# A change to a kernel

A Trainium2 kernel in raw Bass. Each change is traced through the code before it is run; then its result is given, and at the end why.

## The inputs

From the reference program:

~~~python
D_MODEL = 1024
BATCH = 1
SEQ = 256
DEPTH = 1
N_META = 16
CHUNK = 128
META_PAD = (-N_META) % CHUNK
RET_HEADS = 8
RET_DK = 64
RET_DV = 128
RET_QK_W = RET_HEADS * RET_DK
RET_V_W = RET_HEADS * RET_DV
MLA_HEADS = 8
MLA_Q_RANK = 384
MLA_KV_RANK = 256
MLA_NOPE = 64
MLA_ROPE = 32
MLA_DV = 64
MLA_QK = MLA_NOPE + MLA_ROPE
D_FF = ((-(-8 * D_MODEL // 3) + 255) // 256) * 256
ROPE_BASE = 10000.0
RMS_EPS = 1e-6
GN_EPS = 1e-5
SPLIT_SIZES = (RET_QK_W, RET_QK_W, RET_V_W, RET_V_W, MLA_Q_RANK, MLA_KV_RANK, MLA_ROPE, D_MODEL, D_MODEL)
SPLIT_IDX = tuple(int(s) for s in np.cumsum(SPLIT_SIZES)[:-1])
D_IN = int(sum(SPLIT_SIZES))
DEPTH_2 = 2
N_EVEN = (DEPTH_2 + 1) // 2
N_ODD = DEPTH_2 // 2
MIX_W = D_MODEL
A_WIDTH = MIX_W // 2
A_GROUPS = 8
A_GDIM = A_WIDTH // A_GROUPS
B_WIDTH = MIX_W // 2
B_HEADS = 8
B_HDIM = B_WIDTH // B_HEADS
QBLOCK = 128
C_HEADS = 4
C_V = MIX_W // C_HEADS
C_QK = C_V // 2
C_CHUNK = 128
CONV_W = 4
D_FF_2 = 4 * D_MODEL
EPS = 1e-6
def setup_inputs(seed=0):
    out = dict(first_inputs(seed))
    for name, value in second_inputs(seed + 1).items():
        if name != "x":
            out[name + "_2"] = value
    return out
def setup_inputs(seed=0):
    import zlib
    import numpy as np
    out = dict(_drawn_inputs(seed))
    spreads = {}
    factors = {'norm_mix_w': 2.985,
     'ret_gn_w': 6.405,
     'mla_q_norm_w': 8.0,
     'mla_kv_norm_w': 8.0,
     'norm_ffn_w': 3.245,
     'sg_ln_g_2': 3.972,
     'sg_ln_b_2': 8.0,
     'sb_q_norm_g_2': 5.48,
     'sb_k_norm_g_2': 5.459,
     'od_conv_b_2': 8.0,
     'od_i_b_2': 64.0,
     'od_out_norm_g_2': 3.643}
    for name, (base, spread) in spreads.items():
        noise = np.random.default_rng([zlib.crc32(name.encode()), seed]).standard_normal(out[name].shape)
        drawn = base * np.exp(spread * noise) if base else spread * noise
        out[name] = jnp.asarray(drawn.astype(out[name].dtype))
    for name, factor in factors.items():
        out[name] = (out[name] * factor).astype(out[name].dtype)
    return out
~~~

## The kernel

This version passes the check below. Parts that the changes do not touch are left out, as marked.

~~~python
from contextlib import ExitStack
import concourse.bass as bass
from concourse import mybir
F32 = mybir.dt.float32
F32R = mybir.dt.float32r
ALU = mybir.AluOpType
ACT = mybir.ActivationFunctionType
AX_X = mybir.AxisListType.X
P = 128
D = 1024
KT = D // P
S = 256
META = 16
L = S + META
HEADS = 8
D_FF, D_MLP = 2816, 4096
# ... lines 17 to 45 left out
for _name, _w in (("norm_mix", 8), ("gn", 8), ("q_norm", 3), ("kv_norm", 2), ("ffn", 8), ("final", 8),
# ... lines 47 to 51 left out
REGION = {"f1": 3136, "f2": 2176, "f3": 2112, "f4": 2112, "f5": 2048, "f6": 2304}
class Lane:
    def __init__(self, engine, sems, step):
        self.engine, self.sems, self.step = engine, sems, step
# ... lines 56 to 59 left out
    def post(self, ins, name):
        ins.then_inc(self.sems[name], 1)
        self.here[name] = self.here.get(name, 0) + 1
        self.engine.wait_ge(self.sems[name], self.value(name))
    def run(self, ins):
        self.post(ins, self.step)
    def enter(self, i, per):
        self.flush()
        self.i, self.per = i, per
# ... lines 69 to 84 left out
def at(f, n, i):
    return f(n) if i is None else i * (f(n + RING) - f(n)) + f(n)
def plan_chunks(w):
    chunks, index = [], {}
    def add(name, *parts):
        index[name] = len(chunks)
        chunks.append(parts)
    def cols(ap, c0, width, kt=KT):
        v = ap.rearrange("(k p) n -> p k n", p=P)
        return (lambda m: v[:, :, c0:c0 + width]), kt, width
    def stripe(name, ap, c0, n, width=256, kt=KT):
        for j in range(n):
            add(f"{name}{j}", cols(ap, c0 + j * width, width, kt))
# ... lines 98 to 101 left out
    add("c0", cols(w_in, 3072, 256))
    add("c1", cols(w_in, 3328, 256))
    add("c2", cols(w_in, 3584, 160))
# ... lines 105 to 107 left out
    add("uk", cols(w["w_uk"][0], 0, 512, 2))
    add("uv", cols(w["w_uv"][0], 0, 512, 2))
# ... lines 110 to 113 left out
    def hidden_stream(tag, n, up, down):
        for k in range(n):
            add(f"{tag}A{k}", *up(k))
            if k >= 1:
                add(f"{tag}B{k - 1}", *down(k - 1))
        add(f"{tag}B{n - 1}", *down(n - 1))
    def up_cols(ap, width):
        v = ap.rearrange("(k p) n -> p k n", p=P)
        return lambda k: ((lambda c: v[:, :, bass.ds(c * width, width)]), KT, width, k)
# ... lines 123 to 125 left out
    gate, upp = up_cols(w["w_ffn_gate"][0], 128), up_cols(w["w_ffn_up"][0], 128)
    half = w["w_ffn_down"][0]
    ffn_down = down_rows(half, 1)
    hidden_stream("ffn", D_FF // P, lambda k: (gate(k), upp(k)), lambda k: (ffn_down(k),))
# ... lines 130 to 132 left out
    for j in (2, 3, 0, 1):
        add(f"za{j}", cols(ev, 256 * j, 256))
# ... lines 135 to 139 left out
    add("gates", cols(od, 3072, 8))
    for j, c in enumerate(QK_ORDER):
        add(f"qk{c}", cols(od, 256 * c, 256))
        add(f"ov{j}", cols(od, 1024 + 256 * j, 256))
# ... lines 144 to 148 left out
def build(nc, w, params, consts, late, ln_gb, out):
# ... lines 150 to 157 left out
    with ExitStack() as ctx:
        def sb(name, shape, dt=F32):
            return ctx.enter_context(nc.sbuf_tensor(name, shape, dt))
        sems = Sems(lambda name: ctx.enter_context(nc.semaphore(name)))
# ... lines 162 to 164 left out
        x_all = sb("x_all", [P, KT, L])
        x2 = x_all[:, :, META:L]
        u = sb("u", [P, 2, KT, L], F32R)
        v_all = sb("v", [P, 2, KT, S + APART], F32R)
# ... lines 169 to 175 left out
        proj = ctx.enter_context(nc.psum_tensor("proj", [P, 4, 512], F32))
# ... lines 177 to 187 left out
        def f(name, a, *dims):
            n = 1
            for d in dims:
                n *= d
            ap = reg[name][:, a:a + n]
            if len(dims) == 1:
                return ap
            if len(dims) == 2:
                return ap.rearrange("p (a b) -> p a b", a=dims[0])
            return ap.rearrange("p (a b c) -> p a b c", a=dims[0], b=dims[1])
        def W(part, n, off, kt, cols):
            t = (whi, wlo)[part]
            return t[:, n % RING, off:off + kt * cols].rearrange("p (k n) -> p k n", k=kt)
# ... lines 201 to 225 left out
        x_tok = f("f1", 0, 3, D)
        warm = f("f3", 0, P)
        sq = f("f2", 0, KT, L)
# ... lines 229 to 231 left out
        rv_tok, rv_meta = f("f1", 0, 2, D), f("f1", 2 * D, 2, P)
# ... lines 233 to 242 left out
        dec_pairs = [f("f6", 6 * S, 2, REACH), free.rearrange("p (a t) -> p a t", a=2), f("f1", 2304, 2, REACH)]
# ... lines 244 to 248 left out
        q_all = f("f1", 0, 8, S)
# ... lines 250 to 253 left out
        prob = f("f1", 2048, 2, 2, L)
# ... lines 255 to 268 left out
        FFN = dict(tag="ffn", n=D_FF // P, kt=1, k0=0)
        M0 = dict(tag="m0", n=D_MLP // 256, kt=2, k0=D_FF // P)
        M1 = dict(tag="m1", n=D_MLP // 256, kt=2, k0=D_FF // P + D_MLP // 256)
        loop_first = {d["tag"]: index[d["tag"] + "A0"] for d in (FFN, M0, M1)}
        loop_last = [index[f"{d['tag']}B{d['n'] - 1}"] for d in (FFN, M0, M1)]
        in_loop = set()
        for d in (FFN, M0, M1):
# ... lines 276 to 285 left out
        bank_turn = {tag: (order[g - 1] + 1) % 2 for tag, g in loop_first.items()}
# ... lines 287 to 290 left out
        def _(sp):
            def load(n, i=None):
                if n >= RING:
                    sp.wait_ge(sems["lo_ready"], at(lambda m: m - RING + 1, n, i))
# ... lines 295 to 329 left out
            for d, tag in ((FFN, "ffn"), (M0, "m0"), (M1, "m1")):
# ... lines 331 to 333 left out
                if tag == "ffn":
# ... lines 335 to 338 left out
                if tag == "ffn":
# ... lines 340 to 348 left out
        def _(pe):
            mm = nc.tensor.matmul
            def split_mm(o, w_of, x_of, kt, first=True, last=True, skip=False, gate=None):
                ins = None
                for k in range(kt):
                    if gate:
                        gate(k)
                    for j, (a, b) in enumerate(((0, 0), (0, 1), (1, 0))):
                        ins = mm(o, w_of(a, k), x_of(b, k), start=first and k == 0 and j == 0,
                                 stop=last and k == kt - 1 and j == 2, skip_group_check=skip)
                return ins
            def split_wide(bank, w_of, x_of, kt, gate=None):
                for k in range(kt):
                    if gate:
                        gate(k)
                    mm(bank[:, 0:S], w_of(1, k), x_of(0, k), start=k == 0, stop=False, skip_group_check=True)
                    ins = mm(bank, w_of(0, k), x_of(slice(0, 2), k), start=False, stop=k == kt - 1, skip_group_check=True)
                return ins
            def read_out(name):
                pe.wait_ge(sems["proj_free"], order[index.get(name, name)] + 1)
            def begin(n):
                if not isinstance(n, str):
                    pe.wait_ge(sems["lo_ready"], n + 1)
# ... lines 372 to 375 left out
            def finish(ins):
                ins.then_inc(sems["chunk_used"], 1)
            def by_pair(norm_no, **sums):
                def gate(k):
# ... lines 380 to 385 left out
                return gate
            def project(name, blocks=2, src=u, t0=0, t=L, kt=KT, width=256, m=P, step=P, off=0, gate=None, between=None):
                n = index[name]
                _, b = begin(n)
                for j in range(blocks):
                    ins = split_mm(proj[0:m, b + j, 0:t],
                                   lambda a, k: W(a, n, off, kt, width)[:, k, j * step:j * step + m],
                                   lambda a, k: src[:, a, k, t0:t0 + t], kt, gate=gate if j == 0 else None)
# ... lines 394 to 396 left out
            def project_tokens(name, width=256, gate=None):
                n = index[name]
                _, b = begin(n)
                for j in range(2):
                    ins = split_mm(proj[:, b + j, 0:width],
                                   lambda a, k: u[:, a, k, META + j * P:META + (j + 1) * P],
                                   lambda a, k: W(a, n, 0, KT, width)[:, k, :], KT, gate=gate if j == 0 else None)
                finish(ins)
            def square_pair(c, norm_no, tokens=S, second=False):
                pe.wait_ge(sems["sq_ready"], 4 * norm_no + c + 1)
                for k in (2 * c, 2 * c + 1):
                    weights = gains_and_eps[:, k:k + 1].to_broadcast([P, P]) if second else C("ones")
                    ins = mm(aux[:, 0, 0:tokens], weights, sq_of(tokens)[:, k, :], start=k == 0, stop=k == KT - 1,
# ... lines 410 to 422 left out
            def by_half(norm_no):
                def gate(k):
# ... lines 425 to 428 left out
                return gate
            def first_sums():
                for k in range(KT):
                    ins = mm(aux[:, 1, 0:S], C("ones"), sq_of(S)[:, k, :], start=k == 0, stop=k == KT - 1)
# ... lines 433 to 438 left out
            def sq_of(tokens):
                return sq if tokens == L else f("f2", 0, KT, S)
# ... lines 441 to 444 left out
            for k in range(KT):
# ... lines 446 to 453 left out
            for k0 in (0, 4):
                if k0:
                    pe.wait_ge(sems["lo_ready"], 1)
                for j in range(2):
                    for k in range(k0, k0 + 4, 2):
                        if j == 0:
                            pe.wait_ge(sems["u_ready"], k // 2 + 1)
                        ins = split_mm(proj[:, j, 0:S], lambda a, q: W(a, 0, 0, KT, 256)[:, k + q, j * P:(j + 1) * P],
                                       lambda a, q: u[:, a, k + q, META:L], 2, first=k == 0, last=k == 6, skip=True)
            finish(ins)
            pe.wait_ge(sems["x_ready"], KT)
            pe.wait_ge(sems["sq_ready"], 4)
            for k in range(KT):
# ... lines 467 to 473 left out
            project("rq1", t0=META, t=S, gate=token_sums)
# ... lines 475 to 507 left out
            split_mm(proj[:, b, 0:S], lambda a, k: W(a, n, 0, KT, 256)[:, k, 0:P], lambda a, k: u[:, a, k, META:L], KT)
            finish(split_mm(proj[:, b + 1, 0:L], lambda a, k: W(a, n, 0, KT, 256)[:, k, P:2 * P], lambda a, k: u[:, a, k, :], KT))
            n2 = index["c2"]
            _, b = begin(n2)
            split_mm(proj[:, b, 0:L], lambda a, k: W(a, n2, 0, KT, 160)[:, k, 0:P], lambda a, k: u[:, a, k, :], KT)
            finish(split_mm(proj[0:96, b + 1, 0:L], lambda a, k: W(a, n2, 0, KT, 160)[:, k, 64:160], lambda a, k: u[:, a, k, :], KT))
# ... lines 514 to 561 left out
            def query_chunk(j):
                n = index[f"uq{j}"]
                pe.wait_ge(sems["lo_ready"], n + 1)
                read_out(f"gm{2 + j}")
                b = 2 * j
                for q in range(2):
                    ins = split_mm(proj[:, b, q * S:(q + 1) * S],
                                   lambda a, k: W(a, n, 0, 3, 384)[:, k, q * P:(q + 1) * P],
                                   lambda a, k: v[:, a, k, :], 3)
                finish(split_mm(proj[:, b + 1, 0:S], lambda a, k: W(a, n, 0, 3, 384)[:, k, 256:384],
                                lambda a, k: v[:, a, k, :], 3))
            def keys():
                n = index["uk"]
                for c in range(4):
                    if c % 2 == 0:
                        b = begin("uk2" if c else n)[1]
                    ins = split_mm(proj[:, b + c % 2, 0:L], lambda a, k: W(a, n, 0, 2, 512)[:, k, c * P:(c + 1) * P],
# ... lines 579 to 582 left out
            def values(b, o):
                n = index["uv"]
                t, m = KEY_BLOCKS[b]
                return split_mm(o, lambda a, k: ckv_split(a, k)[:, t:t + m], lambda a, k: W(a, n, 0, 2, 512)[:, k, :], 2)
# ... lines 587 to 596 left out
            for h in range(HEADS):
                quarter, turn = slice(32 * (h % 4), 32 * (h % 4) + 32), h // 4
                ins = mm(aux[quarter, 0, 0:S], C("pick1")[:, 1 - turn:33 - turn], d_sq[:, h, :], start=turn == 0, stop=turn == 1,
# ... lines 600 to 636 left out
            def half_chunk(name, j):
                n = index[name]
                tokens, t0 = (u, META) if name[0] == "g" else (v, 0)
                if j == 0:
                    pe.wait_ge(sems["lo_ready"], n + 1)
# ... lines 642 to 647 left out
                ins = split_mm(proj[:, order[n] % 2, j * S:(j + 1) * S], lambda a, k: W(a, n, 0, KT, 256)[:, k, j * P:(j + 1) * P],
                               lambda a, k: tokens[:, a, k, t0:t0 + S], KT, gate=rows_ready if name == "ro0" and j == 0 else None)
# ... lines 650 to 667 left out
            pe.wait_ge(sems["lo_ready"], index["uv"] + 1)
# ... lines 669 to 683 left out
                half_chunk(first, 1)
                mla_values(a)
                if a == 0:
                    pe.wait_ge(sems["gn_factor"], 1)
                    spread_pair(0)
                if a == 1:
                    spread_pair(2)
                    spread_pair(3)
                half_chunk(second, 0)
                half_chunk(second, 1)
                if a == 0:
                    spread_pair(1)
            for c in range(2):
                n = index[f"mo{c}"]
                _, b = begin(n)
                pe.wait_ge(sems["y_mla_ready"], 4)
                for j in range(4):
                    ins = split_mm(proj[:, b + j // 2, (j % 2) * S:(j % 2 + 1) * S],
                                   lambda a, k: W(a, n, 0, 4, 512)[:, k, j * P:(j + 1) * P],
                                   lambda a, k: u[:, a, k, META:L], 4)
                    if j == 1:
                        ins.then_inc(sems["mo_half"], 1)
                finish(ins)
            def project_late(names, cuts, ready, per=2):
                for k0, k1 in zip((0,) + cuts, cuts + (KT,)):
                    for name in names:
                        n = index[name]
                        b = begin(n)[1] if k0 == 0 else 2 * (order[n] % 2)
                        for j in range(2):
                            for k in range(k0, k1, 2):
                                if name == names[0] and j == 0:
                                    pe.wait_ge(sems[ready], k // per + 1)
                                ins = split_mm(proj[:, b + j, 0:S],
                                               lambda a, q: W(a, n, 0, KT, 256)[:, k + q, j * P:(j + 1) * P],
                                               lambda a, q: v[:, a, k + q, :], 2, first=k == 0, last=k == 6, skip=True)
                        if k1 == KT:
                            finish(ins)
            project_late(["wo0"], (6,), "merged_ready")
            for c in range(1, 4):
                project(f"wo{c}", src=v, t=S)
            def hidden_layer(d, norm_no):
                tag, n_h, kt, k0 = d["tag"], d["n"], d["kt"], d["k0"]
                g = loop_first[tag]
                turn = bank_turn[tag]
                def up(n, k, i=None, gate=None, between=None):
                    pe.wait_ge(sems["lo_ready"], at(lambda m: m + 1, n, i))
                    if k0 + k >= 2:
                        pe.wait_ge(sems["hidden_val"], k0 + k - 1 if i is None else i * 2 + (k0 + k - 1))
# ... lines 732 to 739 stand in the diff
                        if between and j == 0:
                            between()
                    finish(ins)
                def down(n, k, i=None, first=False, last=False):
                    pe.wait_ge(sems["lo_ready"], at(lambda m: m + 1, n, i))
                    pe.wait_ge(sems["hidden_ready"], k0 + k + 1 if i is None else i * 2 + (k0 + k + 1))
                    for q in range(kt):
                        for j in range(8):
                            ins = None
                            for s, (a, b) in enumerate(((0, 0), (0, 1), (1, 0))):
                                ins = mm(aux[:, j // 2, (j % 2) * S:(j % 2 + 1) * S],
                                         W(a, n, 0, kt, D)[:, q, j * P:(j + 1) * P], v[:, b, 2 * (k % 2) + q, :],
                                         start=first and q == 0 and s == 0 and j % 2 == 0,
                                         stop=last and q == kt - 1 and s == 2, skip_group_check=True)
                            if last and q == kt - 1 and j in (1, 3, 5):
                                ins.then_inc(sems["down_bank"], 1)
                    finish(ins)
                def turn_residual():
                    for k in range(KT):
                        for b in range(2):
                            mm(aux[:, 2 * b + k // 4, (k % 4) * P:(k % 4 + 1) * P], x2[:, k, b * P:(b + 1) * P], C("ident"),
                               start=k % 4 == 0, stop=False, skip_group_check=True)
                def down_tokens(n, k, i=None, last=False):
                    pe.wait_ge(sems["lo_ready"], at(lambda m: m + 1, n, i))
                    pe.wait_ge(sems["hidden_ready"], k0 + k + 1 if i is None else i * 2 + (k0 + k + 1))
                    for c in range(4):
                        for q in range(kt):
                            for s, (a, b) in enumerate(((0, 0), (0, 1), (1, 0))):
                                ins = mm(aux[:, c, :], v[:, b, 2 * (k % 2) + q, c // 2 * P:(c // 2 + 1) * P],
                                         W(a, n, 0, kt, D)[:, q, c % 2 * 512:(c % 2 + 1) * 512], start=False,
                                         stop=last and q == kt - 1 and s == 2, skip_group_check=True)
                        if last and c < 3:
                            ins.then_inc(sems["down_bank"], 1)
                    finish(ins)
                pe.wait_ge(sems["proj_free"], order[g - 1])
                up(g, 0, gate=by_half(norm_no), between=lambda: whole_sum(norm_no))
                pe.wait_ge(sems["proj_free"], order[g - 1] + 1)
                up(g + 1, 1)
                pe.wait_ge(sems["rms_ready"], norm_no + 1)
                if tag == "m1":
                    turn_residual()
                    down_tokens(g + 2, 0)
                else:
                    down(g + 2, 0, first=True)
                add_down = down_tokens if tag == "m1" else down
                with pe.Fori(0, (n_h - 2) // 2) as i:
                    up(g + 3, 2, i)
                    add_down(g + 4, 1, i)
                    up(g + 5, 3, i)
# ... lines 789 to 791 left out
            pe.wait_ge(sems["hidden_val"], M0["k0"])
            project("sq0", t0=META, t=S, gate=by_pair(2, second=True))
# ... lines 794 to 831 left out
            def sb_suffix(a):
                pe.wait_ge(sems["sb_soft"], a + 1)
                soft = f("f1", 768 * a, 2, 384)
# ... lines 835 to 839 left out
            def sb_values(a):
                pe.wait_ge(sems["sb_attn"], a + 1)
                attn = f("f1", 768 * a, 2, 384)
# ... lines 843 to 885 left out
            for k0 in (0, 4):
                for j in range(2):
                    for k in range(k0, k0 + 4, 2):
# ... lines 889 to 894 left out
                        ins = split_mm(proj[:, b + j, 0:S], lambda a, q: W(a, n, 0, KT, 256)[:, k + q, j * P:(j + 1) * P],
# ... lines 896 to 899 left out
            hidden_layer(M0, 3)
            pe.wait_ge(sems["hidden_val"], M1["k0"])
            project_tokens("gates", 8, gate=by_pair(4))
# ... lines 903 to 981 left out
        def _(eng):
# ... lines 983 to 985 left out
            def split(n, i=None):
                eng.wait_ge(sems[f"raw_landed{n % RING}"], at(lambda m: landed[m], n, i))
                if n >= RING:
                    eng.wait_ge(sems["chunk_used"], at(lambda m: m - RING + 1, n, i))
                wd = width_of(n)
                if n in query_chunks:
                    hi, src = by_kind(whi[:, n % RING, 0:wd]), by_head(raw[:, n % RING, 0:wd])
                    A.run(act(hi[0], src[0], ACT.Copy))
                    A.post(act(hi[1], src[1], ACT.Copy), "hi_ready")
                    return
                A.post(act(whi[:, n % RING, 0:wd], raw[:, n % RING, 0:wd], ACT.Copy), "hi_ready")
# ... lines 997 to 1011 left out
            def scaled(k):
                eng.wait_ge(sems["x_turned"], k + 1)
                A.post(act(u[:, 0, k, :], turned(k), ACT.Copy, scale=V("norm_mix", k)), "u_hi")
# ... lines 1015 to 1017 left out
            A.post(act(whi[:, 0, 0:1024], raw[:, 0, 0:1024], ACT.Copy), "first_left_hi")
            for k in range(4, KT):
                scaled(k)
            eng.wait_ge(sems["raw_landed0"], 16)
            A.post(act(whi[:, 0, 1024:2048], raw[:, 0, 1024:2048], ACT.Copy), "hi_ready")
# ... lines 1023 to 1029 left out
            A.post(act(r_all[:, 0, :], aux[:, 0, 0:L], ACT.Copy), "parts_kept")
# ... lines 1031 to 1052 left out
            def low_norm(b):
# ... lines 1054 to 1056 left out
                for j in range(3):
                    A.post(act(v[:, 0, j, :], acq[:, j, :], ACT.Copy, scale=V("q_norm", j)), "low_hi")
                for j in range(2):
                    A.post(act(ckv_split(0, j), ackv[:, j, :], ACT.Copy, scale=V("kv_norm", j)), "low_hi")
# ... lines 1061 to 1085 left out
            def gate(j):
# ... lines 1087 to 1099 left out
            def y_ret_hi(e):
                eng.wait_ge(sems["chunk_used"], index["uv"] + 1)
                read_out("sp3" if e else "sp1")
                heads = slice(4 * e, 4 * e + 4)
                A.post(act(v[:, 0, heads, :], rg[:, heads], ACT.Copy, scale=0.5), "y_ret_hi")
            def mla_factor(a):
                eng.wait_ge(sems["inv_spread"], a + 1)
                A.post(act(o_mla(a), aux[:, 2, 0:S], ACT.Copy), "inv_kept")
            def y_mla_hi(a):
                eng.wait_ge(sems["chunk_used"], index["gr3"] + 1)
                eng.wait_ge(sems["o_mla_ready"], a + 1)
                A.post(act(u[:, 0, a, META:L], o_mla(a), ACT.Copy), "y_mla_hi")
            def query_part(j):
                n = index[f"uq{j}"]
                eng.wait_ge(sems["chunk_used"], n + 1)
                pb = 2 * j
                A.run(act(q_rope[:, j, :], proj[:, pb + 1, 0:S], ACT.Copy))
                for e in range(2):
                    half = slice(64 * e, 64 * e + 64)
                    ins = act(q_pairs[0:64, e, 2 * j:2 * j + 2, :], proj[half, pb, :].rearrange("p (a t) -> p a t", a=2), ACT.Copy)
# ... lines 1120 to 1134 left out
            eng.wait_ge(sems["chunk_used"], index["uv"] + 1)
            A.post(act(v_tok[0:META, 2, :], aux[0:META, 2, :], ACT.Copy, scale=low_tok[0:META, 2:3]), "v_tok_ready")
            for b in range(2):
                ins = act(v_tok[:, b, :], proj[:, b, :], ACT.Copy, scale=low_tok[:, b:b + 1])
                A.post(ins, "v_tok_ready")
            mla_exp(1)
            for a in range(4):
# ... lines 1142 to 1146 left out
                if a < 2:
                    gate(2 * a)
# ... lines 1149 to 1151 left out
                pump(second - 1)
                if a < 2:
                    gate(2 * a + 1)
                if a == 0:
                    y_ret_hi(0)
                if a == 2:
                    y_mla_hi(0)
                    y_mla_hi(1)
                if a == 3:
                    y_mla_hi(2)
            y_mla_hi(3)
            pump(index["ro3"])
            for j in range(4):
                eng.wait_ge(sems["merged"], j + 1)
                A.post(act(v[:, 0, 2 * j:2 * j + 2, :], yr[:, 2 * j:2 * j + 2], ACT.Copy, scale=0.5), "merged_hi")
                if j == 0:
                    pump(index["mo0"])
            pump(index["mo1"])
            def norm(source, gain, norm_no, eps_ap=eps):
                for c in range(4):
                    if isinstance(source, str):
                        if c == 3:
                            table_for(ACT.Sqrt)
                        pump(index[f"{source}{min(c + 1, 3)}"])
                        read_out(f"{source}{c}")
                    else:
                        eng.wait_ge(sems["x_new"], 4 * source + c + 1)
                    pair = x2[:, 2 * c:2 * c + 2, :]
                    for k in (2 * c, 2 * c + 1):
                        A.post(act(u[:, 0, k, META:L], x2[:, k, :], ACT.Copy, scale=gain(k)), "u_hi")
                    ins = act(f("f2", 0, KT, S)[:, 2 * c:2 * c + 2, :], pair, ACT.Square)
                    A.post(ins, "sq_ready")
                if not isinstance(source, str):
                    pump(loop_last[source] - 1)
                if isinstance(source, str):
                    eng.wait_ge(sems["sum_parts"], norm_no // 2 + 2)
                    A.post(act(r_all[:, 0, 0:S], aux[:, 0, 0:S], ACT.Copy), "parts_kept")
                eng.wait_ge(sems["sumsq"], norm_no + 1)
                scale = 1.0 / 32 / D if isinstance(source, str) else 1.0 / D
                root(aux[:, 0, 0:S], r_all[:, 0, 0:S], scale, eps_ap, "root_ready")
            def hidden_layer(d):
                tag, n_h, k0 = d["tag"], d["n"], d["k0"]
                g = loop_first[tag]
                def step(n, k, i=None):
                    if i is not None:
                        split(n + AHEAD, i)
                    elif k != n_h - 1:
                        pump(n)
# ... lines 1200 to 1209 stand in the diff
                    if tag == "ffn":
                        eng.wait_ge(sems["ffn_gate_scaled"], kk(1))
                        A.post(act(proj[:, 2 * ((k + bank_turn[tag]) % 2), 0:S], f("f1", 0, S), ACT.Tanh, scale=0.5), "ffn_gate_tanh")
                        eng.wait_ge(sems["hidden_val"], kk(1))
                        buffer_free()
                        A.post(act(v[:, 0, 2 * (k % 2), :], f("f1", 256, S), ACT.Copy), "hidden_hi")
                    else:
                        eng.wait_ge(sems["hidden_val"], kk(1))
                        buffer_free()
                        A.post(act(v[:, 0, 2 * (k % 2):2 * (k % 2) + 2, :], f("f1", 512, 2, S), ACT.Copy), "hidden_hi")
# ... lines 1220 to 1226 stand in the diff
                    step(g + 4, None, i)
                A.leave(turns)
                done[0] += 4 * turns
                pump(g + 2 * n_h - 3)
                step(g + 2 * n_h - 3, n_h - 1)
            norm("wo", lambda k: V("ffn", k), 1)
            pump(loop_first["ffn"])
            table_for(ACT.Tanh)
            hidden_layer(FFN)
            table_for(ACT.Sqrt)
            norm(0, lambda k: both_gains[:, k:k + 1], 2, eps_ap=eps_sq)
            eng.wait_ge(sems["first_sums"], 1)
            root(aux[:, 1, 0:S], r_all[:, 1, 0:S], 1.0 / D, eps, "first_root")
            for j, name in enumerate(("sq", "sk")):
                pump(index[f"{name}0"])
                pump(index[f"{name}1"])
                read_out(f"{name}1")
                A.post(act(f("f2", 1024 * j, 4, S), f("f1", 1024 * j, 4, S), ACT.Square), "sb_sq_ready")
            pump(index["za2"])
            eng.wait_ge(sems["sb_sumsq"], 1)
            A.post(act(rows16, aux[:, 0, 0:S], ACT.Sqrt, bias=eps, scale=1.0 / 64), "sb_root")
            table_for(ACT.Gelu_apprx_tanh)
            pump(index["za3"])
            def sb_exp_abs(a):
                soft = f("f1", 768 * a, 2, 384)
                eng.wait_ge(sems["sb_scores"], a + 1)
                A.run(act(soft, sb_z(a), ACT.Abs))
                A.run(act(soft, soft, ACT.Exp, scale=-1.0))
            def sb_log(a):
                soft = f("f1", 768 * a, 2, 384)
                A.post(act(soft, soft, ACT.Ln, bias=one), "sb_log")
            def sb_attn(a):
                eng.wait_ge(sems["sb_suffix"], a + 1)
                A.post(act(f("f1", 768 * a, 2, 384), sb_z(a), ACT.Exp), "sb_attn")
            za = f("f4", 0, 2, D)
            read_out("za3")
            A.post(act(za[:, :, 512:1024], za[:, :, 512:1024], ACT.Gelu_apprx_tanh), "gelu_ready")
            table_for(ACT.Exp)
            pump(index["za0"])
            sb_exp_abs(0)
            sb_exp_abs(1)
            sb_log(0)
            sb_log(1)
            table_for(ACT.Sqrt)
            pump(index["za1"])
            eng.wait_ge(sems["vg_centred"], 1)
            for b in range(2):
                A.run(act(f("f2", 1536, 512), f("f5", 1024, 2, 512)[:, b, :], ACT.Square, accum_out=stat[:, 2 + b:3 + b]))
# ... lines 1275 to 1291 left out
            A.post(act(v[:, 0, 0:4, :], proj[:, pb:pb + 2, :].rearrange("p a (b t) -> p (a b) t", b=2), ACT.Copy), "y_even_hi")
            sb_attn(2)
            sb_attn(3)
            for a in range(2):
                eng.wait_ge(sems["sb_out"], a + 1)
                bank = proj[:, 2 * (order["yb"] % 2) + a, :].rearrange("p (b t) -> p b t", b=2)
                A.post(act(v[:, 0, 4 + 2 * a:6 + 2 * a, :], bank, ACT.Copy), "y_even_hi")
            norm("eo", lambda k: V("mlp2", k), 3)
            hidden_layer(M0)
# ... lines 1301 to 1311 left out
            ow_all, em_all = f("f6", 0, 1536), f("f1", 2072, 4, S)
# ... lines 1313 to 1316 left out
            def conv_first(j):
                c = QK_ORDER[j]
                read_out(f"qk{c}")
                for k in (2 * c, 2 * c + 1):
                    A.post(act(conv_out[:, k, :], f("f1", 0, 8, S + 3)[:, k, 0:S], ACT.Identity, bias=V("conv_b", k), scale=V("conv_w", k)),
# ... lines 1322 to 1345 left out
            def o_squares(h):
                eng.wait_ge(sems["o_num"], h + 1)
                for k in (2 * h, 2 * h + 1):
                    A.run(act(f("f1", 0, 8, S)[:, k, :], aux[:, 3, (k % 2) * S:(k % 2 + 1) * S], ACT.Copy, scale=V("on", k)))
# ... lines 1350 to 1357 left out
            def y_hi(h):
                eng.wait_ge(sems["y_odd_val"], h + 1)
                A.post(act(v[:, 0, 2 * h:2 * h + 2, :], f("f1", 0, 8, S)[:, 2 * h:2 * h + 2, :], ACT.Copy, scale=0.5), "y_odd_hi")
# ... lines 1361 to 1388 left out
            for b in range(2):
                eng.wait_ge(sems["down_bank"], 3 * 2 + 2 * b + 1)
                A.post(act(f("f4", 1024 * b, 512), aux[:, 2 * b, :], ACT.Copy), "left_ready")
# ... lines 1392 to 1399 left out
        def _(eng):
            ve = nc.vector
            B = Lane(eng, sems, "dve_step")
            done = [0]
            free = [0]
            def tt(o, a, b, op):
                return ve.tensor_tensor(o, a, b, op)
# ... lines 1407 to 1410 left out
            def split(n, i=None):
                eng.wait_ge(sems["hi_ready"], at(lambda m: m + 1, n, i))
                wd = width_of(n)
                s = n % RING
                if n in query_chunks:
                    lo, src, hi = by_kind(wlo[:, s, 0:wd]), by_head(raw[:, s, 0:wd]), by_kind(hi32(whi[:, s, 0:wd]))
                    B.run(tt(lo[0], src[0], hi[0], ALU.subtract))
                    B.post(tt(lo[1], src[1], hi[1], ALU.subtract), "lo_ready")
                    return
                B.post(tt(wlo[:, s, 0:wd], raw[:, s, 0:wd], whi[:, s, 0:wd].bitcast(F32), ALU.subtract), "lo_ready")
# ... lines 1421 to 1424 left out
            def arrive(name, urgent=False):
# ... lines 1426 to 1428 left out
                eng.wait_ge(sems["chunk_used"], n + 1)
# ... lines 1430 to 1466 left out
            for k in range(4, KT):
                first_lo(k)
            eng.wait_ge(sems["hi_ready"], 1)
            B.post(tt(wlo[:, 0, 1024:2048], raw[:, 0, 1024:2048], hi32(whi[:, 0, 1024:2048]), ALU.subtract), "lo_ready")
            done[0] = 1
            for k in range(4, KT):
                keep(k)
            B.run(tt(both_gains, par[:, PAR_COLS["final"][0]:PAR_COLS["final"][0] + KT],
                     par[:, PAR_COLS["mix2"][0]:PAR_COLS["mix2"][0] + KT], ALU.mult))
            final_gains = par[:, PAR_COLS["final"][0]:PAR_COLS["final"][0] + KT]
            B.run(tt(gains_and_eps, final_gains, final_gains, ALU.mult))
            B.run(ts(gains_and_eps, gains_and_eps, EPS, ALU.add))
# ... lines 1479 to 1493 left out
            B.post(tt(q_ret, q_ret, preq, ALU.add), "q_roped")
# ... lines 1495 to 1506 left out
            B.post(tt(k_ret, k_ret, prek, ALU.add), "k_roped")
# ... lines 1508 to 1528 left out
            B.post(tt(krr, krr, akr[64:96, :], ALU.add), "kr_roped")
# ... lines 1530 to 1555 left out
            for h in range(HEADS):
# ... lines 1557 to 1560 left out
                if h < 4:
# ... lines 1562 to 1565 left out
                    freed(stt(g2, proj[:, pb:pb + 2, 0:S], 1.0, g2, ALU.add, ALU.mult))
# ... lines 1567 to 1576 left out
            def key_part(half):
                if half == 0:
                    eng.wait_ge(sems["first_keys"], 1)
                else:
                    eng.wait_ge(sems["chunk_used"], index["uk"] + 1)
# ... lines 1582 to 1601 left out
            def rope_part(i):
                part = slice(32 * i, 32 * i + 32)
                B.post(tt(q_quads[64:96, i], q_turn[part], q_cos[part], ALU.add), "q_mla_roped")
# ... lines 1605 to 1622 left out
            def gated_part(j):
# ... lines 1624 to 1627 left out
                freed(stt(y2, y2, 1.0, src, ALU.add, ALU.mult))
# ... lines 1629 to 1684 left out
            def merge(j):
                n = index[f"mo{j // 2}"]
                if j % 2:
                    eng.wait_ge(sems["chunk_used"], n + 1)
# ... lines 1689 to 1692 left out
                ins = stt(th_m[:, pair], th_m[:, pair], 1.0, bank, ALU.add, ALU.mult)
                (freed if j % 2 else B.run)(ins)
                B.post(tt(yr[:, pair], yr[:, pair], th_m[:, pair], ALU.add), "merged")
# ... lines 1696 to 1698 left out
                B.post(stt(v[:, 1, pair, :], yr[:, pair], 0.5, hi32(v[:, 0, pair, :]), ALU.mult, ALU.subtract), "merged_ready")
            merge(0)
            pump(index["mo1"] - 2)
            merge(1)
            merged_lo(0)
            merge(2)
            merged_lo(1)
            merged_lo(2)
            merge(3)
            merged_lo(3)
            pump(index["mo0"])
            pump(index["mo1"])
            def add_blocks(name, gain, norm_no):
                for c in range(4):
                    b = arrive(f"{name}{c}")
                    t = x2[:, 2 * c:2 * c + 2, :]
                    freed(tt(t, t, proj[:, b:b + 2, 0:S], ALU.add))
                    pump(index[f"{name}{min(c + 1, 3)}"])
                    lo_pair(c, gain, norm_no)
            def add_late(name, gain, norm_no):
                for c in range(4):
                    b = arrive(f"{name}{c}", urgent=True)
                    t = x2[:, 2 * c:2 * c + 2, :]
                    freed(tt(t, t, proj[:, b:b + 2, 0:S], ALU.add))
                    if c == 0:
                        continue
                    pump(index[f"{name}{c}"])
                    if c == 1:
                        lo_pair(0, gain, norm_no)
                    lo_pair(c, gain, norm_no)
            rms, half_rms = r_all[:, 0, 0:S], r_all[:, 1, 0:S]
            def token_factors(no):
                eng.wait_ge(sems["r_turned"], no)
                B.post(ve.tensor_copy(r_tok, aux[:, 0, 0:2]), "r_tok_ready")
            def norm_scale(norm_no):
                eng.wait_ge(sems["root_ready"], norm_no + 3)
                B.post(ve.reciprocal(rms, rms), "rms_ready")
            def hidden_layer(d, no, gain=None, norm_no=None):
                tag, n_h, k0 = d["tag"], d["n"], d["k0"]
                g = loop_first[tag]
                def step(n, k, i=None):
                    if i is not None:
                        split(n + AHEAD, i)
                    elif k != n_h - 1:
                        pump(n)
                    if k is None:
                        return
                    kk = (lambda c: k0 + k + c if i is None else i * 2 + (k0 + k + c))
# ... lines 1747 to 1755 stand in the diff
                        eng.wait_ge(sems["hidden_hi"], kk(1))
# ... lines 1757 to 1763 stand in the diff
                        eng.wait_ge(sems["hidden_hi"], kk(1))
                        B.post(tt(v[:, 1, slot:slot + 2, :], hid, hi32(v[:, 0, slot:slot + 2, :]), ALU.subtract), "hidden_ready")
                if tag == "ffn":
                    B.run(ts(half_rms, rms, 0.5, ALU.mult))
# ... lines 1768 to 1774 stand in the diff
                    step(g + 3, 2, i)
                    step(g + 4, None, i)
                B.leave(turns)
                done[0] += 4 * turns
                pump(g + 2 * n_h - 3)
                step(g + 2 * n_h - 3, n_h - 1)
                for c in range(4 if gain else 0):
                    if c < 3:
                        eng.wait_ge(sems["down_bank"], 3 * no + c + 1)
                    else:
                        eng.wait_ge(sems["chunk_used"], g + 2 * n_h)
                    pair = x2[:, 2 * c:2 * c + 2, :]
                    B.post(tt(pair, pair, auxh[:, 2 * c:2 * c + 2, :], ALU.add), "x_new")
                    if gain and c:
                        lo_pair(c - 1, gain, norm_no)
                if gain:
                    lo_pair(3, gain, norm_no)
                    pump(loop_last[no] - 1)
            add_blocks("wo", lambda k: V("ffn", k), 1)
            norm_scale(1)
            hidden_layer(FFN, 0, lambda k: both_gains[:, k:k + 1], 2)
            rf = r_all[:, 1, 0:S]
            norm_scale(2)
            pre = (f("f1", 0, 4, S), f("f1", 1024, 4, S))
            fin = (f("f3", 0, 4, S), f("f3", 1024, 4, S))
            B.run(ts(qg8, V("sb_q"), 0.125, ALU.mult))
            def qk_raw(j, c, urgent=False):
                b = arrive(f"{'sq' if j == 0 else 'sk'}{c}", urgent=urgent)
                freed(tt(pre[j][:, 2 * c:2 * c + 2, :], proj[:, b:b + 2, 0:S], bc(rms, 2), ALU.mult))
            def final_scale(k0, k1):
                for k in range(k0, k1):
                    B.run(stt(x2[:, k, :], x2[:, k, :], V("final", k), rf, ALU.mult, ALU.mult))
            qk_raw(0, 0, urgent=True)
            eng.wait_ge(sems["late_in"], 16)
            B.run(ve.reduce_sum(small[:, 54:58], C("ident").rearrange("p (g c) -> p c g", g=4)[:, 0:4], AX_X))
            B.run(ve.tensor_copy(f("f5", 0, 4, 64), small[:, 54:58][:, :, None].to_broadcast([P, 4, 64])))
            B.run(ve.tensor_copy(ident_r, C("ident")))
            B.run(ts(mask_r, LC("mask_strict")[:, 0:P], 1.0, ALU.subtract, MASKED, ALU.mult))
            qk_raw(0, 1)
            eng.wait_ge(sems["first_root"], 1)
            B.run(ve.reciprocal(rf, rf))
            final_scale(0, 2)
            qk_raw(1, 0)
            token_factors(1)
            final_scale(2, 6)
            qk_raw(1, 1)
            def per_token(name, dst, width=256, urgent=False):
                b = arrive(name, urgent)
# ... lines 1823 to 1843 left out
            def sb_soft(a):
                soft = f("f1", 768 * a, 2, 384)
                eng.wait_ge(sems["sb_log"], a + 1)
                B.post(stt(soft, sb_z(a), 0.0, soft, ALU.max, ALU.add), "sb_soft")
# ... lines 1848 to 1863 left out
            B.post(tt(vg, vg, bc(ln[:, 1, :], 2), ALU.add), "vg_ready")
# ... lines 1865 to 1871 left out
            for g in range(8):
                c = slice(g * 64, (g + 1) * 64)
                m = proj[:, pb + g // 4, (g % 4) * P:(g % 4 + 1) * P].rearrange("p (b c) -> p b c", b=2)
                ins = stt(vg[:, :, c], m, V("sg_b", g), za[:, :, c], ALU.add, ALU.mult)
# ... lines 1876 to 1891 left out
            hidden_layer(M0, 1, lambda k: V("mix2", 8 + k), 4)
# ... lines 1893 to 1901 left out
            B.post(tt(ga, ga, bc(par[:, ib:ib + 8], 2), ALU.add), "gates_raw")
            rows, cum, ones_row = f("f6", 1536, 3, S), f("f6", 1280, S), f("f6", 1024, S)
            conv_in, conv_out = f("f1", 0, 8, S + 3), f("f3", 0, 8, S)
            def qk_part(c):
                b = arrive(f"qk{c}", urgent=True)
                freed(tt(conv_in[:, 2 * c:2 * c + 2, 3:S + 3], proj[:, b:b + 2, 0:S], bc(rms, 2), ALU.mult))
# ... lines 1908 to 1915 left out
            def row_sums():
                eng.wait_ge(sems["gates_turned"], 1)
                B.run(ve.tensor_copy(rows[:, 1, :], aux[:, 2, 0:S]))
                B.run(ve.tensor_tensor_scan(cum, ones_row, rows[:, 1, :], 0.0, ALU.mult, ALU.add))
                B.run(tt(rows[:, 0, :], aux[:, 1, 0:S], cum, ALU.subtract))
                B.run(ve.tensor_tensor_scan(rows[:, 1, :], rows[:, 0, :], rows[:, 0, :], 0.0, ALU.max, ALU.max))
                B.post(tt(rows[:, 2, :], cum, rows[:, 1, :], ALU.add), "rows_ready")
            def conv(c):
                for k in (2 * c, 2 * c + 1):
                    o = conv_out[:, k, :]
                    eng.wait_ge(sems["conv_first"], 2 * QK_ORDER.index(c) + k % 2 + 1)
                    for q in range(1, 4):
                        if q > 1:
                            B.run(ins)
                        ins = stt(o, conv_in[:, k, q:q + S], V("conv_w", 8 * q + k), o, ALU.mult, ALU.add)
# ... lines 1931 to 1933 left out
            def conv_silu(c):
                t = conv_out[:, 2 * c:2 * c + 2, :]
                eng.wait_ge(sems["conv_tanh"], QK_ORDER.index(c) + 1)
                B.post(stt(t, f("f2", 0, 8, S)[:, 2 * c:2 * c + 2, :], 1.0, t, ALU.add, ALU.mult), "conv_done")
            ov, osd_of = f("f5", 0, 2, D), lambda h: f("f6", 1536 + 384 * (h % 2), 384)
            ow = lambda h: f("f6", 384 * h, 384)
            oh, og = f("f1", 0, 8, S), f("f4", 0, 8, S)
# ... lines 1941 to 1943 left out
            def og_part(h):
                b = arrive(f"og{h}", urgent=True)
                freed(tt(og[:, 2 * h:2 * h + 2, :], proj[:, b:b + 2, 0:S], bc(rms, 2), ALU.mult))
# ... lines 1947 to 1951 left out
            def o_denominator(h):
                eng.wait_ge(sems["o_den"], h + 1)
                B.run(stt(dmax, aux[:, 2, 0:S], -1.0, f("f1", 2072, 4, S)[:, h, :], ALU.mult, ALU.max))
                B.run(tt(dmax, aux[:, 2, 0:S], dmax, ALU.max))
                B.post(stt(dmax, dmax, EPS, dmax, ALU.mult, ALU.mult), "o_max")
            def o_mean(h):
                eng.wait_ge(sems["o_sum"], h + 1)
                B.post(stt(mean, aux[:, h % 2, 0:S], 1.0 / 256, dmax, ALU.mult, ALU.add), "o_mean")
# ... lines 1960 to 1964 left out
            def y_value(h):
                t = oh[:, 2 * h:2 * h + 2, :]
                eng.wait_ge(sems["gate_tanh"], 13 + h)
                B.post(stt(t, og[:, 2 * h:2 * h + 2, :], 1.0, t, ALU.add, ALU.mult), "y_odd_val")
# ... lines 1969 to 2040 left out
            eng.wait_ge(sems["chunk_used"], len(chunks))
# ... lines 2042 to 2071 left out
def packed_vectors(a):
# ... lines 2073 to 2080 left out
    parts = {"norm_mix": col(a["norm_mix_w"]), "gn": col(a["ret_gn_w"]), "q_norm": col(a["mla_q_norm_w"]),
             "kv_norm": col(a["mla_kv_norm_w"]), "ffn": col(a["norm_ffn_w"]), "final": col(a["norm_final_w"]),
# ... lines 2083 to 2113 left out
~~~

## The check

Each version is built for the chip and then run in the instruction-level simulator with its race detector on. The run must end, and the outputs must be finite and agree with the reference within bounds. A version can fail by a data race, a semaphore race, a deadlock, NaN or inf, wrong values, a read of memory that it has not written, or a refusal by the build. The simulator fills memory that was never written with NaN and refuses most reads of bytes that still belong to an earlier tile. The race detector takes semaphore waits and drains, with what follows from them, as order. Queue order serves between TensorE's matmuls and transposes, except in the row-tile case below; on another engine it does not order a compute instruction's write after an earlier compute instruction's read, whatever the distance. It also counts as data races, when nothing orders them, two engines on one PSUM bank and 32-partition quadrant, reads included; two matmuls from different row tiles of one tiling mode into one bank and quadrant; and two Pool instructions in which different Q7 cores both read or both write the same 16 partitions, the cores being counted from each operand's start partition. A wait on an engine's compute instruction covers its earlier compute instructions. Most reads of SBUF or PSUM bytes last written under another tensor's name are refused, padding included.

## Change 1, to the kernel above

~~~diff
--- before.py
+++ after.py
@@ -732,8 +732,8 @@
                     for j in range(2):
                         first_gate = gate if j == 0 else None
                         if tag == "ffn":
-                            ins = split_mm(proj[:, 2 * ((k + turn) % 2) + j, 0:S], lambda a, q: W(a, n, 1024 * j, KT, P)[:, q, :],
-                                           lambda a, q: u[:, a, q, META:L], KT, gate=first_gate)
+                            ins = split_wide(proj[:, 2 * ((k + turn) % 2) + j, :], lambda a, q: W(a, n, 1024 * j, KT, P)[:, q, :],
+                                             lambda a, q: u[:, a, q, META:L], KT, gate=first_gate)
                         else:
                             ins = split_wide(proj[:, 2 * ((k + turn) % 2) + j, :], lambda a, q: W(a, n, 0, KT, 256)[:, q, j * P:(j + 1) * P],
                                            lambda a, q: u[:, a, q, META:L], KT, gate=first_gate)
@@ -1200,10 +1200,9 @@
                     if k is None:
                         return
                     kk = (lambda c: k0 + k + c if i is None else i * 2 + (k0 + k + c))
-                    if tag != "ffn":
-                        b = 2 * ((k + bank_turn[tag]) % 2)
-                        eng.wait_ge(sems["chunk_used"], at(lambda m: m + 1, n, i))
-                        A.post(act(f("f1", 1024, 2, S), proj[:, b:b + 2, S:2 * S], ACT.Copy), "low_kept")
+                    b = 2 * ((k + bank_turn[tag]) % 2)
+                    eng.wait_ge(sems["chunk_used"], at(lambda m: m + 1, n, i))
+                    A.post(act(f("f1", 1024, 2, S), proj[:, b:b + 2, S:2 * S], ACT.Copy), "low_kept")
                     def buffer_free():
                         if k >= 1:
                             eng.wait_ge(sems["chunk_used"], at(lambda m: m, g + 2 * k - 1, i))
@@ -1220,7 +1219,7 @@
                 step(g, 0)
                 turns = (n_h - 2) // 2
                 with eng.Fori(0, turns) as i:
-                    A.enter(i, {"hi_ready": 4, "low_kept": 0 if tag == "ffn" else 2, "hidden_hi": 2, "ffn_gate_tanh": 2 if tag == "ffn" else 0})
+                    A.enter(i, {"hi_ready": 4, "low_kept": 2, "hidden_hi": 2, "ffn_gate_tanh": 2 if tag == "ffn" else 0})
                     step(g + 1, 1, i)
                     step(g + 2, None, i)
                     step(g + 3, 2, i)
@@ -1747,9 +1746,11 @@
                     eng.wait_ge(sems["chunk_used"], at(lambda m: m + 1, n, i))
                     b, slot = 2 * ((k + bank_turn[tag]) % 2), 2 * (k % 2)
                     if tag == "ffn":
-                        g0, hid, up = f("f1", 0, S), f("f1", 256, S), f("f1", 512, S)
-                        B.post(tt(g0, proj[:, b, 0:S], rms, ALU.mult), "ffn_gate_scaled")
-                        B.run(tt(up, proj[:, b + 1, 0:S], half_rms, ALU.mult))
+                        g0, hid, up, both = f("f1", 0, S), f("f1", 256, S), f("f1", 512, S), f("f1", 1536, 2, S)
+                        eng.wait_ge(sems["low_kept"], kk(1))
+                        B.run(tt(both, proj[:, b:b + 2, 0:S], f("f1", 1024, 2, S), ALU.add))
+                        B.post(tt(g0, both[:, 0, :], rms, ALU.mult), "ffn_gate_scaled")
+                        B.run(tt(up, both[:, 1, :], half_rms, ALU.mult))
                         eng.wait_ge(sems["ffn_gate_tanh"], kk(1))
                         B.run(stt(g0, proj[:, b, 0:S], 1.0, g0, ALU.add, ALU.mult))
                         B.post(tt(hid, g0, up, ALU.mult), "hidden_val")
@@ -1757,7 +1758,7 @@
                         B.post(tt(v[:, 1, slot, :], hid, hi32(v[:, 0, slot, :]), ALU.subtract), "hidden_ready")
                     else:
                         rl, hid, both = f("f1", 0, 2, S), f("f1", 512, 2, S), f("f1", 1536, 2, S)
-                        eng.wait_ge(sems["low_kept"], kk(1) - M0["k0"])
+                        eng.wait_ge(sems["low_kept"], kk(1))
                         B.run(tt(both, proj[:, b:b + 2, 0:S], f("f1", 1024, 2, S), ALU.add))
                         B.run(stt(rl, both, 0.0, bc(rms, 2), ALU.max, ALU.mult))
                         B.post(tt(hid, rl, rl, ALU.mult), "hidden_val")
@@ -1768,7 +1769,7 @@
                 step(g, 0)
                 turns = (n_h - 2) // 2
                 with eng.Fori(0, turns) as i:
-                    B.enter(i, {"lo_ready": 4, "hidden_val": 2, "hidden_ready": 2, "dve_step": 4,
+                    B.enter(i, {"lo_ready": 4, "hidden_val": 2, "hidden_ready": 2, "dve_step": 6 if tag == "ffn" else 4,
                                 "ffn_gate_scaled": 2 if tag == "ffn" else 0})
                     step(g + 1, 1, i)
                     step(g + 2, None, i)
~~~

### Trace

1. The hunks in order.
- PE `up`, ffn branch: `split_mm` into columns `0:S` becomes `split_wide` into the full 512-column bank `2*((k+turn)%2)+j`. The operands are weight slot `n` at offset `1024*j` and `u[:, a, q, META:L]`.
- ACT `step`: the `chunk_used` wait and the copy of `proj[:, b:b+2, S:2*S]` into f1 1024..1535 now run for ffn too, posting `low_kept`.
- ACT `A.enter`: `low_kept` is 2 per turn for every tag.
- DVE ffn step: wait on `low_kept`, a new sum `both` in f1 1536..2047, and `g0` and `up` computed from it.
- DVE MLP step: the wait loses `- M0["k0"]`.
- DVE `B.enter`: `dve_step` is 6 for ffn, else 4.

2. Are the wide matmul's operands and sums right? `split_wide` calls `w_of(1, k)` with `x_of(0, k)` into `bank[:, 0:S]`, then `w_of(0, k)` with `x_of(slice(0, 2), k)` into the whole bank. The lambda gives `W(1, n, 1024*j, KT, P)[:, q, :]`, a [128,128] stationary operand, and `u[:, 0:2, q, META:L]`, a moving operand of 2 x 256 = 512 columns. 512 fp32 fill exactly one 2 KiB bank. Columns 0..255 collect lo·hi + hi·hi, and 256..511 collect hi·lo. These are the three products that `split_mm` formed, so the two halves must be added once.

3. Do the accumulate bits suit it? At k=0 the narrow matmul has `start=True`. The Trainium skill's PSUM page says this clears the bits of the whole 2 KiB bank in the written quadrants. The wide matmul then adds in columns 0..255, whose bits are set, and overwrites in 256..511, whose bits are clear. For k=1..7 both halves add. ACT's Tanh write into the bank two steps earlier neither sets nor clears bits, and the next k=0 clears them anyway. No stale value survives.

4. Is `u` lo ready for the first up? `gate(k)` precedes both matmuls of k when j=0. The old path read both parts of `u` at that k under the same gate, so the wide read needs nothing newer. At j=1 all eight k have been gated. `between` still runs after j=0 and writes aux through `whole_sum`, not proj.

5. Does the wider write meet a late reader of columns 256..511? Before `up(g, 0)` PE waits `proj_free` at `order[g-1]`, and before `up(g+1, 1)` at `order[g-1]+1`. These waits free whole bank pairs. The wo chunks used only `0:S`; earlier users lie behind the same counter.

6. Inside the layer, up k waits `hidden_val >= k-1`. For k=2 that is 1, the post of step 0. DVE posts it after `both` read proj and after `g0` read the tanh result. ACT's read of the upper halves finished before `low_kept` 1, which DVE waited for before `both`. So up(2) into step 0's banks follows both engines' reads. Middle, k=12: wait 11, step 10's post. Last, k=21: wait 20, step 19's post. The following `sq0` waits `hidden_val` 22, the post of step 21.

7. Can ACT and DVE meet on one proj bank? ACT's copy reads b and b+1. DVE's first proj read of that step, `tt(both, ...)`, comes behind `low_kept`. ACT's Tanh writes bank b after `ffn_gate_scaled`, which follows the completed `B.run` of `both`. While Tanh runs, DVE's `up` multiply reads no PSUM at all. DVE's `stt(g0, proj[:, b, 0:S], ...)` waits `ffn_gate_tanh`. ACT's copy for step k+1 takes the other pair, and comes after `hidden_val` of step k. No overlap remains, and PE is then writing the other pair or aux.

8. Is the f1 scratch overwritten too soon? ACT's low copy for k+1 overwrites 1024..1535, last read by DVE's `both` of step k. ACT passed `hidden_val >= kk(1)` in step k, and that post comes after `both`. `both` at 1536..2047 is written and read only by DVE, with `B.run` and `B.post` each waiting for completion. The layout is g0 0..255, hid 256..511, up 512..767, low 1024..1535, both 1536..2047: disjoint, and inside 3136.

9. Does anything else live in f1 1024..2047 during ffn? `q_all` belongs to attention, which finished before wo. The homes of `yr` and `th_m` are left out, but their last reads are in `merge` and `merged_lo`, before `add_blocks`, and DVE's `merged_ready` feeds wo and hence chunk g. The late constants load somewhere in left-out lines. However, `pre` fills f1 0..2047 from the first `qk_raw` calls, while `LC("mask_strict")` is read after `qk_raw(0, 0)`. The later soft tiles cover 0..3071 too, so a late table with later readers cannot sit in 1024..2047. After ffn, `pre[1]` is written by DVE at 1024; ACT's last copy there is ordered by `low_kept` 22.

10. Counts of `low_kept`. Ffn has n_h = 2816/128 = 22: step 0 posts 1, ten turns post 2..21, the last step posts 22. DVE waits kk(1): 1; then for i=0, k=1: 2 and k=2: 3; for i=9: 20 and 21; last k=21: 22. M0 has k0=22, so its first wait is 23 and its sixteen steps end at 38. M1 starts at 39, with k0=38. Removing the subtraction agrees with this. The ACT engine alone increments the semaphore.

11. Counts of `dve_step`. An ffn step now has three `B.run` calls: `both`, `up`, and the `stt` on g0. Two steps per turn give 6, as declared; for these chunks `split` uses `post` only. MLP steps have two, giving 4. `low_kept` 2 per turn also matches ACT's two non-None steps.

12. Can the new edge close a cycle? ACT in step k first splits a chunk ahead, then waits `chunk_used` n+1, raised by PE's up, which needs `lo_ready` n+1 and `hidden_val` k-1. DVE splits, waits the same `chunk_used`, then `low_kept`. The DVE split needs ACT's `hi_ready`, which ACT issues before its low copy. PE's up k needs nothing from ACT's copy k. At the first step DVE reaches the layer after `norm_scale(1)`, which needs ACT's root; ACT posts that before entering the layer. The order is acyclic, the same shape at first, middle and last steps. The exact AHEAD is in unseen lines and unchanged.

13. Is each new operand legal? ACT reads PSUM and writes SBUF. `both` takes one PSUM input and one SBUF input, as VectorE requires. `g0` and `up` read only SBUF, starting at partition 0. Step `both[:, 1, :]` is the up half, since j=1 filled bank b+1 from offset 1024.

14. Nothing found stands as a fault. The riskiest new access is ACT's reuse of f1 1024..1535 at step k+1, closed by `eng.wait_ge(sems["hidden_val"], kk(1))` in step k. The next riskiest is PE's rewrite of the upper bank half, closed by up's `hidden_val` wait. The forecast is a pass, with residual doubt from left-out lines.

Verdict before the run: it passes the check (chance of passing: 91 in 100).

### Result

The version passed the check.

## Why change 1 passed

A near version failed with a data race:

~~~text
PsumBankConflict: PSUM bank conflict (core 0): DVE READ(proj) and the earlier Activation READ(proj) both use PSUM bank 2, partitions 0-31, and nothing orders them: the earlier instruction is Activation instruction #171 and engine DVE is only synchronized with Activation instructions through #169.
Prior Instruction I-5755 : ACT Activation wait:S[chunk_used]>=38 out=[dt.float32@f1_set+1024:[[3136, 128], [1, 512]]] in=[dt.float32@proj_set+1280:[[2048, 128], [512, 2], [1, 256]], 0, 1, 0] func=ActivationFunctionType.Copy  update:S[low_kept]++1
[cut]
~~~

From that version to this one:

~~~diff
--- before.py
+++ after.py
@@ -1747,7 +1747,9 @@
                     b, slot = 2 * ((k + bank_turn[tag]) % 2), 2 * (k % 2)
                     if tag == "ffn":
-                        g0, hid, up = f("f1", 0, S), f("f1", 256, S), f("f1", 512, S)
-                        B.post(tt(g0, proj[:, b, 0:S], rms, ALU.mult), "ffn_gate_scaled")
-                        B.run(tt(up, proj[:, b + 1, 0:S], half_rms, ALU.mult))
+                        g0, hid, up, both = f("f1", 0, S), f("f1", 256, S), f("f1", 512, S), f("f1", 1536, 2, S)
+                        eng.wait_ge(sems["low_kept"], kk(1))
+                        B.run(tt(both, proj[:, b:b + 2, 0:S], f("f1", 1024, 2, S), ALU.add))
+                        B.post(tt(g0, both[:, 0, :], rms, ALU.mult), "ffn_gate_scaled")
+                        B.run(tt(up, both[:, 1, :], half_rms, ALU.mult))
                         eng.wait_ge(sems["ffn_gate_tanh"], kk(1))
                         B.run(stt(g0, proj[:, b, 0:S], 1.0, g0, ALU.add, ALU.mult))
@@ -1757,5 +1759,5 @@
                     else:
                         rl, hid, both = f("f1", 0, 2, S), f("f1", 512, 2, S), f("f1", 1536, 2, S)
-                        eng.wait_ge(sems["low_kept"], kk(1) - M0["k0"])
+                        eng.wait_ge(sems["low_kept"], kk(1))
                         B.run(tt(both, proj[:, b:b + 2, 0:S], f("f1", 1024, 2, S), ALU.add))
                         B.run(stt(rl, both, 0.0, bc(rms, 2), ALU.max, ALU.mult))
@@ -1768,5 +1770,5 @@
                 turns = (n_h - 2) // 2
                 with eng.Fori(0, turns) as i:
-                    B.enter(i, {"lo_ready": 4, "hidden_val": 2, "hidden_ready": 2, "dve_step": 4,
+                    B.enter(i, {"lo_ready": 4, "hidden_val": 2, "hidden_ready": 2, "dve_step": 6 if tag == "ffn" else 4,
                                 "ffn_gate_scaled": 2 if tag == "ffn" else 0})
                     step(g + 1, 1, i)
~~~

The riskiest place is the pair of proj banks that ACT and DVE now both read in every ffn step. ACT copies `proj[:, b:b+2, S:2*S]` to f1, while DVE reads columns `0:S` of the same banks. Both engines are released by the same `chunk_used` count, so that count puts no order between them.

The line that holds is `eng.wait_ge(sems["low_kept"], kk(1))`, placed before `B.run(tt(both, ...))`. It also guarantees that f1 1024..1535 is filled before the sum reads it.

The near version kept ACT's copy, but its DVE went from `chunk_used` straight to `tt(g0, proj[:, b, 0:S], rms, ALU.mult)`. The message shows ACT reading `proj_set+1280`, which is bank 2, column 256, with update `low_kept`. DVE, likely in that g0 multiply, read bank 2 while synchronized only through ACT #169, not #171. The deciding rule is in the check and in the skill's PSUM page: two engines on one bank and quadrant collide, reads and disjoint columns included. By the code, that version also left the hi·lo term out of the sums; no run shows this.

The counts agree as well: `low_kept` runs 1..22 in ffn and continues at 23 in M0, and three `B.run` calls per step, two steps per turn, make `dve_step` 6.

On a chip. No chip run of this version is shown, and a pass in the simulator leaves that open.

The trace in hindsight. The forecast was right. Step 7 decided it: it put ACT's upper-half copy before DVE's first proj read through `low_kept`, the very order that the near version lacks. Steps 10 and 11 recount correctly: 22 ffn posts, M0 from 23 to 38, M1 from 39, and three runs per ffn step. Step 14 ranked reuse of f1 1024..1535 as the riskiest access, whereas the near failure was the bank conflict closed in step 7. Step 9 rested on left-out lines for `yr`, `th_m` and the late tables, and step 12 left the split distance AHEAD open. The pass settles both doubts for the simulator's run only.

To carry over. When a matmul is widened so that a second engine copies one half of its PSUM bank, check that the first engine's reads of the other half and that copy are ordered, one after the other, since a shared wait on the matmul leaves the two readers unordered. Recount the per-turn semaphore constants and any offset on a counter that an earlier layer now also raises.
